# A change to a kernel

A Trainium2 kernel in Tile. Each change is traced through the code before it is run; then its result is given, and at the end why.

## The inputs

From the reference program:

~~~python
D_MODEL = 1024
BATCH = 1
SEQ = 1024
DEPTH = 1
GRID_W = 64
CTX_LEN = 256
D_FOURIER = 256
FOURIER_GROUPS = 4
D_CONV = 256
CONV_WIDTH = 31
N_NA_HEADS = 8
NA_HEAD_DIM = 64
D_NA = N_NA_HEADS * NA_HEAD_DIM
WIN_ROWS = 8
WIN_COLS = 16
QKV_START = D_FOURIER + 2 * D_CONV
KV_START = QKV_START + D_NA
D_IN = QKV_START + 3 * D_NA
D_MIX = D_FOURIER + D_CONV + D_NA
D_FF = 4 * D_MODEL
N_MOD = 6
RMS_EPS = 1e-6
LN_EPS = 1e-5
kernel_name = "hymba_style_fourier_conformer_natten_dit"
_drawn_inputs = setup_inputs
def setup_inputs(seed: int = 0) -> dict:
    key = jax.random.key(seed)
    ks = jax.random.split(key, 24)
    def nrm(k, shape, scale):
        return jax.random.normal(k, shape, jnp.float32) * scale
    return {
        "x": nrm(ks[0], (BATCH, SEQ, D_MODEL), 1.0),
        "c": nrm(ks[1], (BATCH, D_MODEL), 1.0),
        "ctx": nrm(ks[2], (BATCH, CTX_LEN, D_MODEL), 1.0),
        "c_ctx": nrm(ks[3], (D_MODEL,), 1.0),
        "ada_w": nrm(ks[4], (DEPTH, D_MODEL, N_MOD * D_MODEL), D_MODEL ** -0.5),
        "ada_b": nrm(ks[5], (DEPTH, N_MOD * D_MODEL), 0.02),
        "norm1_g": 1.0 + nrm(ks[6], (DEPTH, D_MODEL), 0.05),
        "norm2_g": 1.0 + nrm(ks[7], (DEPTH, D_MODEL), 0.05),
        "w_in": nrm(ks[8], (DEPTH, D_MODEL, D_IN), D_MODEL ** -0.5),
        "w_fourier": nrm(ks[9], (DEPTH, D_FOURIER, D_FOURIER), D_FOURIER ** -0.5),
        "conv_dw_w": nrm(ks[10], (DEPTH, CONV_WIDTH, D_CONV), CONV_WIDTH ** -0.5),
        "conv_dw_b": nrm(ks[11], (DEPTH, D_CONV), 0.02),
        "conv_norm_g": 1.0 + nrm(ks[12], (DEPTH, D_CONV), 0.05),
        "conv_norm_b": nrm(ks[13], (DEPTH, D_CONV), 0.02),
        "conv_pw_w": nrm(ks[14], (DEPTH, D_CONV, D_CONV), D_CONV ** -0.5),
        "conv_pw_b": nrm(ks[15], (DEPTH, D_CONV), 0.02),
        "na_rpb": nrm(ks[16], (DEPTH, N_NA_HEADS, 2 * WIN_ROWS - 1, 2 * WIN_COLS - 1), 0.1),
        "w_out": nrm(ks[17], (DEPTH, D_MIX, D_MODEL), D_MIX ** -0.5),
        "mlp_w1": nrm(ks[18], (DEPTH, D_MODEL, D_FF), D_MODEL ** -0.5),
        "mlp_w2": nrm(ks[19], (DEPTH, D_FF, D_MODEL), D_FF ** -0.5),
        "final_norm_g": 1.0 + nrm(ks[20], (D_MODEL,), 0.05),
    }
def setup_inputs(seed=0):
    import zlib
    import numpy as np
    out = dict(_drawn_inputs(seed))
    spreads = {}
    factors = {'norm1_g': 3.158,
     'conv_dw_b': 8.0,
     'conv_norm_g': 5.448,
     'conv_norm_b': 27.729,
     'conv_pw_b': 21.424,
     'na_rpb': 8.0}
    for name, (base, spread) in spreads.items():
        noise = np.random.default_rng([zlib.crc32(name.encode()), seed]).standard_normal(out[name].shape)
        drawn = base * np.exp(spread * noise) if base else spread * noise
        out[name] = __import__('jax').numpy.asarray(drawn.astype(out[name].dtype))
    for name, factor in factors.items():
        out[name] = (out[name] * factor).astype(out[name].dtype)
    return out
~~~

## The kernel

This version passes the check below.

~~~python
from contextlib import ExitStack
import numpy as np
import concourse.bass as bass
import concourse.tile as tile
from concourse import mybir
from concourse.masks import make_identity
F32 = mybir.dt.float32
F32R = mybir.dt.float32r
BF16 = mybir.dt.bfloat16
AF = mybir.ActivationFunctionType
ALU = mybir.AluOpType
AX = mybir.AxisListType
P = 128
D = 1024
NCB = 8
BIG = 1.0e30
RMS_EPS = 1e-6
LN_EPS = 1e-5
C_CC, C_AB, C_NG, C_DW, C_CV = 0, 16, 64, 80, 142
C_END = 150
def f(ap):
    return ap.bitcast(F32)
class Trunk:
    def __init__(self, ctx, tc, I, out, dbg=None):
        self.tc, self.nc, self.I, self.out = tc, tc.nc, I, out
        self.dbg = dbg or {}
        ep = ctx.enter_context
        self.cp = ep(tc.tile_pool(name="cp", bufs=1))
        self.up = ep(tc.tile_pool(name="up", bufs=20))
        self.p5 = ep(tc.tile_pool(name="p5", bufs=5))
        self.p2 = ep(tc.tile_pool(name="p2", bufs=7))
        self.sp = ep(tc.tile_pool(name="sp", bufs=8))
        self.ps2 = ep(tc.tile_pool(name="ps2", bufs=2, space=bass.MemoryType.PSUM))
        self.ps1 = ep(tc.tile_pool(name="ps1", bufs=2, space=bass.MemoryType.PSUM))
        self.bg = []
    def unit(self, shape, dtype, name):
        return self.up.tile(shape, dtype, tag="u", name=name)
    def t5(self, shape, dtype, name):
        return self.p5.tile(shape, dtype, tag="t5", name=name)
    def t2(self, shape, dtype, name):
        return self.p2.tile(shape, dtype, tag="t2", name=name)
    def s1(self, w, name):
        return self.sp.tile([P, w], F32, tag="s1", name=name, bufs=14)
    def big(self, name):
        return self.ps2.tile([P, 1024], F32, tag="S", name=name)
    def bank(self, name, tag="A"):
        return self.ps1.tile([P, 512], F32, tag=tag, name=name)
    def bankx(self, name):
        self.nb = getattr(self, "nb", 0) + 1
        return self.bank(name, "AO"[self.nb % 2])
    def step(self, budget):
        while self.bg and budget > 0:
            try:
                budget -= next(self.bg[0])
            except StopIteration:
                self.bg.pop(0)
    def drain(self, gen=None):
        while self.bg and (gen is None or gen in self.bg):
            try:
                next(self.bg[0])
            except StopIteration:
                self.bg.pop(0)
    def dump(self, name, ap):
        if name in self.dbg:
            self.nc.sync.dma_start(self.dbg[name], ap)
    def mm3(self, out, lh, ll, rh, rl, start, stop):
        mm = self.nc.tensor.matmul
        mm(out, lh, rh, start=start, stop=False)
        mm(out, lh, rl, start=False, stop=False)
        mm(out, ll, rh, start=False, stop=stop)
    def load_raw(self, src, name):
        raw = self.t5([P, 1024], F32, "raw_" + name)
        self.nc.sync.dma_start(raw, src)
        return raw
    def split(self, raw, name):
        u = self.unit([P, 2, 1024], F32R, "w_" + name)
        self.nc.scalar.copy(u[:, 0], raw)
        self.nc.vector.tensor_sub(u[:, 1], raw, f(u[:, 0]))
        return u
    def load_split(self, src, name):
        return self.split(self.load_raw(src, name), name)
    def rstd(self, ssq, n, eps, name):
        nc = self.nc
        r = self.s1(2, name)
        nc.gpsimd.tensor_scalar(r[:, 0:1], ssq, 1.0 / n, eps, op0=ALU.mult, op1=ALU.add)
        nc.gpsimd.tensor_tensor(r[:, 1:2], r[:, 0:1], self.mhalf, op=ALU.pow)
        return r[:, 1:2]
    def ssq(self, x, name):
        junk = self.t2([P, 1024], BF16, "junk_" + name)
        s = self.s1(1, "ssq_" + name)
        self.nc.scalar.activation(junk, x, AF.Square, accum_out=s)
        return s
    def consts(self):
        nc, I, cp = self.nc, self.I, self.cp
        self.cv = cp.tile([P, C_END], F32, name="cv")
        nc.sync.dma_start(self.cv, I["cv"])
        self.ident = cp.tile([P, P], F32, name="ident")
        make_identity(nc, self.ident)
        self.mhalf = cp.tile([P, 1], F32, name="mhalf")
        nc.gpsimd.memset(self.mhalf, -0.5)
        self.ones = cp.tile([P, P], F32, name="ones")
        nc.gpsimd.memset(self.ones, 1.0)
        cv = self.cv
        self.cc = cp.tile([P, 8, 2], F32, name="cc")
        nc.scalar.activation(self.cc.rearrange("p a b -> p (a b)"), cv[:, C_CC:C_CC + 16], AF.Silu)
        self.cst = self.unit([P, 8, P], F32R, "cst")
        nc.gpsimd.memset(self.cst.bitcast(F32).rearrange("p a b -> p (a b)"), 0.0)
        nc.vector.tensor_copy(self.cst[:, :, 0:2], self.cc)
        nc.vector.tensor_sub(self.cst[:, :, 2:4], self.cc, f(self.cst[:, :, 0:2]))
        self.sel = cp.tile([P, 2], F32, name="sel")
        nc.vector.tensor_add(self.sel, self.ident[:, 0:2], self.ident[:, 2:4])
        self.ab = cv[:, C_AB:C_AB + 48].rearrange("p (j m) -> p j m", m=8)
        self.ng = cv[:, C_NG:C_NG + 16].rearrange("p (j m) -> p j m", m=8)
        self.dw = cv[:, C_DW:C_DW + 62].rearrange("p (t w) -> p t w", w=31)
        self.cvec = cv[:, C_CV:C_CV + 8].rearrange("p (t w) -> p t w", w=4)
        self.ab1 = cp.tile([P, 2, 8], F32, name="ab1")
        nc.vector.tensor_scalar_add(self.ab1[:, 0], self.ab[:, 1], 1.0)
        nc.vector.tensor_scalar_add(self.ab1[:, 1], self.ab[:, 4], 1.0)
        self.G1 = cp.tile([P, 8, 2], F32, name="G1")
        self.SH1 = cp.tile([P, 8, 2], F32, name="SH1")
        self.modc = cp.tile([P, 4, 8], F32, name="modc")
        self.ucol = cp.tile([P, 2, 2], F32, name="ucol")
        self.ufc = cp.tile([P, 2, 2], F32, name="ufc")
    def load_ada(self, s):
        nc = self.nc
        if s % 2 == 0:
            self.ada_raw[s] = [self.t5([P, 1024], F32, f"ada{s}_{r}") for r in range(4)]
        else:
            us = [self.unit([P, 2, 1024], F32, f"ada{s}_{r}") for r in range(2)]
            self.ada_raw[s] = [us[r // 2][:, r % 2] for r in range(4)]
        for r in range(4):
            nc.sync.dma_start(self.ada_raw[s][r], self.I["ada_a"][s, r])
    def split_ada(self, s, r, eng=None):
        nc = self.nc
        raw = self.ada_raw[s][r]
        u = self.unit([P, 2, 1024], F32R, f"adu{s}_{r}")
        nc.scalar.copy(u[:, 0], raw)
        (eng or nc.vector).tensor_sub(u[:, 1], raw, f(u[:, 0]))
        self.ada_u.setdefault(s, []).append(u)
    def mods_mm(self, s):
        nc = self.nc
        us = self.ada_u.pop(s)
        ps = self.bank(f"mr{s}", "O")
        n = 0
        for r in range(4):
            for a in range(2):
                for j in range(2):
                    nc.tensor.matmul(ps, self.cst[:, 2 * r + a, :], us[r][:, j, a * 512:(a + 1) * 512],
                                     start=(n == 0), stop=(n == 15))
                    n += 1
        return ps
    def mods_col(self, s, ps):
        nc = self.nc
        row = self.t2([P, 512], F32, f"mrow{s}")
        nc.scalar.copy(row[0:4], ps[0:4])
        pc = self.bank(f"mc{s}", "O")
        for c in range(4):
            nc.tensor.matmul(pc[:, 2 * c:2 * c + 2], row[0:4, c * P:(c + 1) * P], self.sel[0:4], start=True, stop=True)
        for a in range(2):
            m = 2 * s + a
            nc.vector.tensor_scalar(self.G1[:, m, :], pc[:, 4 + 2 * a:6 + 2 * a], self.ab1[:, 0, m:m + 1],
                                    self.ng[:, 0, m:m + 1], op0=ALU.add, op1=ALU.mult)
            nc.vector.tensor_scalar_add(self.SH1[:, m, :], pc[:, 2 * a:2 * a + 2], self.ab[:, 0, m:m + 1])
    def norm_evac(self, hi, lo, ps, G, SH, n, name, eng=None):
        nc = self.nc
        t = self.t2([P, n], F32, "ne_" + name)
        nc.scalar.activation(hi, ps, AF.Identity, scale=G, bias=SH)
        nc.vector.tensor_scalar(t, ps, G, SH, op0=ALU.mult, op1=ALU.add)
        (eng or nc.vector).tensor_sub(lo, t, f(hi))
    def norm1(self, pieces):
        nc, I = self.nc, self.I
        self.ada_raw, self.ada_u = {}, {}
        self.hn = [None] * 8
        xu = [self.unit([P, 2, 1024], F32, f"x{i}") for i in range(4)]
        def load_x(h):
            for i in range(4 * h, 4 * h + 4):
                nc.sync.dma_start(xu[i // 2][:, i % 2], I["xp"][i])
        def norm_x(lo, hi):
            for i in range(lo, hi):
                xi = xu[i // 2][:, i % 2]
                r = self.rstd(self.ssq(xi, f"x{i}"), D, RMS_EPS, f"rx{i}")
                nc.vector.tensor_scalar_mul(xi, xi, r)
        def tr(m, h):
            if self.hn[m] is None:
                self.hn[m] = self.unit([P, 2, 1024], F32R, f"hn{m}")
            u = self.hn[m]
            tp = self.bankx(f"tp{m}_{h}")
            for q in range(4):
                i = 4 * h + q
                nc.tensor.transpose(tp[:, q * P:(q + 1) * P], xu[i // 2][:, i % 2, m * P:(m + 1) * P], self.ident)
            sl = slice(h * 512, h * 512 + 512)
            self.norm_evac(u[:, 0, sl], u[:, 1, sl], tp, self.G1[:, m, 0:1], self.SH1[:, m, 0:1], 512, f"x{m}_{h}",
                           nc.gpsimd if h else None)
        def mms(m):
            for k in range(len(pieces)):
                for h in range(2):
                    sl = slice(h * 512, h * 512 + 512)
                    self.mm3(accs[k][:, sl], ws[k][:, 0, m * P:(m + 1) * P], ws[k][:, 1, m * P:(m + 1) * P],
                             self.hn[m][:, 0, sl], self.hn[m][:, 1, sl], m == 0, m == 7)
        pool = nc.gpsimd
        self.load_ada(0)
        load_x(0)
        self.load_ada(1)
        for r in range(4):
            self.split_ada(0, r, pool if r % 2 == 0 else None)
        ps = self.mods_mm(0)
        load_x(1)
        norm_x(0, 3)
        self.mods_col(0, ps)
        norm_x(3, 4)
        wr = [self.load_raw(s, f"p{k}") for k, s in enumerate(pieces)]
        self.load_ada(2)
        tr(0, 0)
        self.split_ada(1, 0, pool)
        tr(1, 0)
        for r in range(1, 4):
            self.split_ada(1, r, pool if r % 2 == 0 else None)
        ps = self.mods_mm(1)
        norm_x(4, 8)
        ws = [self.split(x, f"p{k}") for k, x in enumerate(wr)]
        self.mods_col(1, ps)
        self.load_ada(3)
        accs = [self.big(f"acc{k}") for k in range(len(pieces))]
        tr(2, 0), tr(3, 0)
        for m in range(4):
            tr(m, 1)
            self.split_ada(2, m)
        ps = self.mods_mm(2)
        mms(0)
        self.mods_col(2, ps)
        mms(1)
        for k in range(4):
            self.split_ada(3, k)
            tr(4 + k // 2, k % 2)
        ps = self.mods_mm(3)
        mms(2)
        self.mods_col(3, ps)
        mms(3), mms(4)
        for k in range(4):
            tr(6 + k // 2, k % 2)
        for m in range(5, 8):
            mms(m)
        return accs
    def norm_ctx(self):
        nc, I = self.nc, self.I
        xc = self.unit([P, 2, 1024], F32, "xc")
        for i in range(2):
            nc.sync.dma_start(xc[:, i], I["ctxp"][i])
            r = self.rstd(self.ssq(xc[:, i], f"c{i}"), D, RMS_EPS, f"rc{i}")
            nc.vector.tensor_scalar_mul(xc[:, i], xc[:, i], r)
        self.hc = [self.unit([P, 4, 2, 256], F32R, f"hc{g}") for g in range(2)]
        for m2 in range(4):
            tp = self.bankx(f"tpc{m2}")
            for a in range(2):
                for i in range(2):
                    nc.tensor.transpose(tp[:, (2 * a + i) * P:(2 * a + i + 1) * P],
                                        xc[:, i, (2 * m2 + a) * P:(2 * m2 + a + 1) * P], self.ident)
            for a in range(2):
                m = 2 * m2 + a
                u = self.hc[m // 4]
                self.norm_evac(u[:, m % 4, 0], u[:, m % 4, 1], tp[:, a * 256:(a + 1) * 256],
                               self.G1[:, m, 1:2], self.SH1[:, m, 1:2], 256, f"c{m}")
    def gemv_acc(self, j, acc):
        nc = self.nc
        for kt in range(8):
            raw = self.t5([P, 1024], F32, f"gr{j}_{kt}")
            nc.sync.dma_start(raw, self.I["ada_r"][j, kt])
            c = self.cc[:, kt, 0:1]
            if kt == 0:
                nc.vector.tensor_scalar_mul(acc, raw, c)
            else:
                nc.vector.scalar_tensor_tensor(acc, raw, c, acc, op0=ALU.mult, op1=ALU.add)
            yield 1.2
    def gemv(self, j):
        nc = self.nc
        acc = self.t5([P, 1024], F32, f"ga{j}")
        yield from self.gemv_acc(j, acc)
        ps = self.bank(f"gp{j}")
        for m in range(8):
            nc.tensor.matmul(ps[:, m:m + 1], acc[:, m * P:(m + 1) * P], self.ones[:, 0:1], start=True, stop=True)
        if j == 2:
            nc.vector.tensor_add(self.modc[:, j], ps[:, 0:8], self.ab1[:, 1])
            nc.vector.tensor_mul(self.modc[:, j], self.modc[:, j], self.ng[:, 1])
        else:
            nc.vector.tensor_add(self.modc[:, j], ps[:, 0:8], self.ab[:, 2 + j])
        yield 0.3
    def bcast(self, col, name):
        nc = self.nc
        bc = self.t5([P, 1024], F32, name)
        for h in range(2):
            dg = self.t2([P, 512], F32, f"{name}d{h}")
            ps = self.bank(f"{name}p{h}")
            for q in range(4):
                nc.vector.tensor_scalar_mul(dg[:, q * P:(q + 1) * P], self.ident, col[:, 4 * h + q:4 * h + q + 1])
            nc.tensor.matmul(ps, self.ones, dg, start=True, stop=True)
            nc.scalar.copy(bc[:, h * 512:(h + 1) * 512], ps)
        return bc
    def proj(self, w, name, ctx=False):
        lat = self.big("pj_" + name)
        for kt in range(8):
            wh, wl = w[:, 0, kt * P:(kt + 1) * P], w[:, 1, kt * P:(kt + 1) * P]
            hn = self.hn[kt]
            for h in range(2):
                sl = slice(h * 512, h * 512 + 512)
                self.mm3(lat[:, sl], wh, wl, hn[:, 0, sl], hn[:, 1, sl], kt == 0, kt == 7)
        if not ctx:
            return lat
        pc = self.bank("pc_" + name)
        for kt in range(8):
            wh, wl = w[:, 0, kt * P:(kt + 1) * P], w[:, 1, kt * P:(kt + 1) * P]
            hc = self.hc[kt // 4]
            self.mm3(pc[:, 0:256], wh, wl, hc[:, kt % 4, 0], hc[:, kt % 4, 1], kt == 0, kt == 7)
        return lat, pc
    def proj_v(self, wv):
        nc = self.nc
        self.V = [self.unit([P, 4, 512], F32, f"V{g}") for g in range(2)]
        self.kvc = self.unit([P, 2048], F32, "kvc")
        for i in range(10):
            ps = self.bankx(f"pv{i}")
            for kt in range(8):
                if i < 8:
                    a = self.hn[kt]
                    ah, al = a[:, 0, i * P:(i + 1) * P], a[:, 1, i * P:(i + 1) * P]
                else:
                    a = self.hc[kt // 4]
                    ah, al = a[:, kt % 4, 0, (i - 8) * P:(i - 7) * P], a[:, kt % 4, 1, (i - 8) * P:(i - 7) * P]
                w = wv[kt // 2]
                o = (kt % 2) * 512
                self.mm3(ps, ah, al, w[:, 0, o:o + 512], w[:, 1, o:o + 512], kt == 0, kt == 7)
            dst = self.V[i // 4][:, i % 4] if i < 8 else self.kvc[:, 1024 + (i - 8) * 512:1024 + (i - 7) * 512]
            nc.scalar.copy(dst, ps)
            self.step(4.0)
    @staticmethod
    def nat(ap, lo=0):
        return ap.rearrange("p (r c j) -> p c r j", c=8, j=8)
    @staticmethod
    def att(ap):
        return ap.rearrange("p (c r j) -> p c r j", r=16, j=8)
    def glu(self, t, gate, a_acc):
        nc = self.nc
        nc.vector.tensor_mul(self.nat(self.cvv[:, t]), self.att(a_acc), self.att(gate))
    def gate(self, t, acc):
        nc = self.nc
        g = self.t5([P, 1024], F32, f"gate{t}")
        nc.scalar.activation(g, acc, AF.Sigmoid)
        return g
    def conv_taps(self):
        nc = self.nc
        self.cva = self.unit([P, 2, 1024], F32, "cva")
        for t in range(2):
            v, a = self.cvv[:, t], self.cva[:, t]
            nc.vector.tensor_scalar(a, v, self.dw[:, t, 15:16], self.cvec[:, t, 0:1], op0=ALU.mult, op1=ALU.add)
            yield 0.8
            for w in range(31):
                s = w - 15
                if s == 0:
                    continue
                o0, o1 = max(0, -s), 1024 - max(0, s)
                nc.vector.scalar_tensor_tensor(a[:, o0:o1], v[:, o0 + s:o1 + s], self.dw[:, t, w:w + 1], a[:, o0:o1],
                                               op0=ALU.mult, op1=ALU.add)
                yield 1.2
    def conv_ln(self):
        nc = self.nc
        yn = self.unit([P, 8, 256], F32, "yn")
        for i in range(8):
            ps = self.bankx(f"cl{i}")
            for t in range(2):
                nc.tensor.transpose(ps[:, t * P:(t + 1) * P], self.cva[:, t, i * P:(i + 1) * P], self.ident)
            st = self.s1(6, f"st{i}")
            mv = self.s1(2, f"mv{i}")
            nc.vector.bn_stats(st, ps[:, 0:256])
            nc.vector.bn_aggr(mv, st)
            r = self.rstd(mv[:, 1:2], 1.0, LN_EPS, f"rl{i}")
            nc.vector.tensor_scalar(yn[:, i], ps[:, 0:256], mv[:, 0:1], r, op0=ALU.subtract, op1=ALU.mult)
            yield 1
        self.csl = self.unit([P, 2, 1024], F32, "csl")
        for t in range(2):
            for h in range(2):
                ps = self.bankx(f"cb{t}{h}")
                for q in range(4):
                    nc.tensor.transpose(ps[:, q * P:(q + 1) * P], yn[:, 4 * h + q, t * P:(t + 1) * P], self.ident)
                dst = self.csl[:, t].rearrange("p (c r j) -> p r c j", r=16, j=8)[:, 8 * h:8 * h + 8]
                nc.scalar.activation(dst, ps.rearrange("p (r c j) -> p r c j", c=8, j=8), AF.Silu,
                                     scale=self.cvec[:, t, 1:2], bias=self.cvec[:, t, 2:3])
                yield 1
    def mixdst(self, kt, h):
        key = (kt // 2, h)
        if key not in self.mix:
            self.mix[key] = self.unit([P, 2, 2, 512], F32R, f"mx{key[0]}_{h}")
        u = self.mix[key]
        return u[:, kt % 2, 0], u[:, kt % 2, 1]
    def conv_pw(self):
        nc = self.nc
        pw = self.t2([P, 2, 256], F32, "pw")
        nc.sync.dma_start(pw, self.I["pw"])
        for o in range(2):
            for h in range(2):
                ps = self.bankx(f"cp{o}{h}")
                for t in range(2):
                    nc.tensor.matmul(ps, pw[:, t, o * P:(o + 1) * P], self.csl[:, t, h * 512:(h + 1) * 512],
                                     start=(t == 0), stop=(t == 1))
                hi, lo = self.mixdst(2 + o, h)
                b = self.cvec[:, o, 3:4]
                nc.scalar.activation(hi, ps, AF.Identity, bias=b)
                nc.vector.scalar_tensor_tensor(lo, ps, b, f(hi), op0=ALU.add, op1=ALU.subtract)
                yield 1
    def four_fold(self, t, acc):
        nc = self.nc
        if t == 0:
            self.uf = self.unit([P, 2, 1024], F32, "uf")
            self.eo = self.unit([P, 2, 2, 512], F32, "eo")
        u = self.uf[:, t]
        nc.scalar.copy(self.nat(u), self.att(acc))
        e, o = self.eo[:, t, 0], self.eo[:, t, 1]
        rev = u[:, 513:1024][:, ::-1]
        nc.vector.tensor_add(e[:, 1:512], u[:, 1:512], rev)
        nc.vector.tensor_sub(o[:, 1:512], u[:, 1:512], rev)
        nc.vector.tensor_copy(e[:, 0:1], u[:, 0:1])
        nc.vector.memset(o[:, 0:1], 0.0)
        nc.vector.tensor_copy(self.ucol[:, t, 0:1], u[:, 512:513])
        ev = self.s1(2, f"evod{t}")
        nc.vector.reduce_sum(ev, u.rearrange("p (k two) -> p two k", two=2), axis=AX.X)
        nc.vector.tensor_sub(self.ucol[:, t, 1:2], ev[:, 0:1], ev[:, 1:2])
    def four_tabs(self):
        self.tabs = []
        for ch in range(4):
            tb = self.t5([P, 1024], F32, f"tab{ch}")
            self.nc.sync.dma_start(tb, self.I["tab"][ch])
            self.tabs.append(tb)
    def fourier(self):
        nc, I = self.nc, self.I
        dft = self.t2([P, 2, P], F32, "dft")
        nc.sync.dma_start(dft, I["dft"])
        self.ec = self.unit([P, 4, 512], F32, "ec")
        ps = self.bank("fc")
        for t in range(2):
            nc.tensor.matmul(ps[:, 2 * t:2 * t + 2], dft[:, 0], self.ucol[:, t], start=True, stop=True)
        nc.vector.tensor_scalar_mul(self.ufc.rearrange("p a b -> p (a b)"), ps[:, 0:4], 1.0 / 256.0)
        for ch in range(4):
            ps = self.bankx(f"fd{ch}")
            for t in range(2):
                for s in range(2):
                    nc.tensor.matmul(ps[:, s * 256 + t * P:s * 256 + (t + 1) * P],
                                     self.eo[:, t, s, ch * P:(ch + 1) * P], dft[:, s], start=True, stop=True)
            nc.scalar.copy(self.ec[:, ch], ps)
            yield 1
        alt = self.t2([P, 512], F32, "alt")
        nc.sync.dma_start(alt, I["alt"])
        self.ft = self.unit([P, 2, 1024], F32, "ft")
        for t in range(2):
            A, B = self.bank(f"fA{t}", "A"), self.bank(f"fB{t}", "O")
            for s, dst in ((0, A), (1, B)):
                for ch in range(4):
                    nc.tensor.matmul(dst, self.ec[:, ch, s * 256 + t * P:s * 256 + (t + 1) * P],
                                     self.tabs[ch][:, s * 512:(s + 1) * 512], start=(ch == 0), stop=(ch == 3))
            T = self.t2([P, 512], F32, f"fT{t}")
            T2 = self.t2([P, 513], F32, f"fT2{t}")
            nc.vector.scalar_tensor_tensor(T, alt, self.ufc[:, t, 0:1], A, op0=ALU.mult, op1=ALU.add)
            dst = self.ft[:, t].rearrange("p (c r j) -> p r c j", r=16, j=8)
            v = "p (r c j) -> p r c j"
            nc.vector.tensor_sub(dst[:, 0:8], T.rearrange(v, c=8, j=8), B.rearrange(v, c=8, j=8))
            nc.vector.tensor_add(T2[:, 0:512], T, B)
            nc.vector.tensor_copy(T2[:, 512:513], self.ufc[:, t, 1:2])
            nc.vector.tensor_copy(dst[:, 8:16], T2[:, 1:513][:, ::-1].rearrange(v, c=8, j=8))
            yield 1
        wf = self.t2([P, 2, 256], F32, "wf")
        nc.sync.dma_start(wf, I["wf"])
        for o in range(2):
            for h in range(2):
                ps = self.bankx(f"fw{o}{h}")
                for t in range(2):
                    nc.tensor.matmul(ps, wf[:, t, o * P:(o + 1) * P], self.ft[:, t, h * 512:(h + 1) * 512],
                                     start=(t == 0), stop=(t == 1))
                hi, lo = self.mixdst(o, h)
                nc.scalar.copy(hi, ps)
                nc.vector.tensor_sub(lo, ps, f(hi))
                yield 1
    def load_masks(self):
        nc = self.nc
        self.mask = self.cp.tile([P, 2, 384], BF16, name="mask")
        for j in range(2):
            mr = self.t2([P, 384], F32, f"mraw{j}")
            nc.sync.dma_start(mr, self.I["mask"][j])
            nc.gpsimd.tensor_copy(self.mask[:, j], mr)
    def tables(self, h):
        nc = self.nc
        F = self.I["rpb"]
        ft = self.t2([P, 496], F32, f"F{h}")
        nc.sync.dma_start(ft, bass.AP(F.tensor, F.offset + 992 * h, [[31, 16], [1, 8], [1, 496]]))
        ut = self.t5([P, 1280], F32, f"ut{h}")
        nc.gpsimd.memset(ut.rearrange("p (a b) -> p a b", b=640)[:, :, 0:256], 0.0)
        v = ft[:, :]
        rev = bass.AP(v.tensor, v.offset + 15 * 31 + 23, [list(v.ap[0]), [-8, 3], [-31, 16], [-1, 8]])
        for j, o in ((0, 256), (1, 896)):
            nc.vector.tensor_tensor(ut[:, o:o + 384].rearrange("p (d a b) -> p d a b", a=16, b=8),
                                    self.mask[:, j].rearrange("p (d a b) -> p d a b", a=16, b=8), rev, op=ALU.subtract)
        return ut
    def att_s(self, p, cb, h, st):
        nc = self.nc
        qa, ka, kb, uts = st["pair"][p]
        rows = slice(64 * h, 64 * h + 64)
        S = self.big(f"S{p}_{cb}_{h}")
        c0, c1 = max(0, cb - 1), min(7, cb + 1)
        nl = (c1 - c0 + 1) * P
        lo, co = (256, 512) if cb == 0 else (512, 256)
        ks = slice(c0 * P, c0 * P + nl)
        qs = slice(cb * P, (cb + 1) * P)
        mm = nc.tensor.matmul
        mm(S[:, co:co + 256], qa[:, h, qs], kb[:, 1024 + 256 * h:1280 + 256 * h], start=True, stop=False)
        mm(S[:, lo:lo + nl], qa[:, h, qs], ka[:, h, ks], start=True, stop=False)
        mm(S[:, co:co + 256], qa[rows, h, qs], kb[rows, 1536:1792], start=False, stop=True)
        mm(S[:, lo:lo + nl], qa[rows, h, qs], kb[rows, ks], start=False, stop=True)
        n = nl + 256
        uo = 384 if cb == 0 else (0 if cb == 7 else 640)
        pt = self.t2([P, 640], F32, f"P{p}_{cb}_{h}")
        mz = st["z"][(p, cb)]
        nm = self.s1(1, f"nm{p}_{cb}_{h}")
        nc.vector.tensor_tensor_reduce(out=pt[:, 0:n], in0=S[:, 256:256 + n], in1=uts[h][:, uo:uo + n], scale=1.0,
                                       scalar=3.0e38, op0=ALU.add, op1=ALU.min, accum_out=nm)
        nc.scalar.activation(pt[:, 0:n], pt[:, 0:n], AF.Exp, scale=-1.0, bias=nm, accum_out=mz[:, h:h + 1])
        loc = [(c, (lo - 256) // P + c - c0) for c in range(c0, c1 + 1)]
        cx = [(8 + c, (co - 256) // P + c) for c in range(2)]
        st["P"][(p, cb, h)] = (pt, sorted(loc + cx, key=lambda z: z[1]))
    def att_t(self, p, cb, h, st):
        nc = self.nc
        pt, ch = st["P"].pop((p, cb, h))
        n = len(ch)
        sb = self.t2([P, 640], F32, f"PT{p}_{cb}_{h}")
        n0 = 3 if n == 5 else 2
        for part, (a, b) in enumerate(((0, n0), (n0, n))):
            ps = self.bank(f"pt{p}_{cb}_{h}_{part}", "A")
            for i in range(a, b):
                nc.tensor.transpose(ps[:, (i - a) * P:(i - a + 1) * P], pt[:, i * P:(i + 1) * P], self.ident)
            w = (b - a) * P
            if part == 0:
                nc.scalar.copy(sb[:, a * P:b * P], ps[:, 0:w])
            else:
                nc.vector.tensor_copy(sb[:, a * P:b * P], ps[:, 0:w])
        st["T"][(p, cb, h)] = (sb, ch)
    def att_pv(self, p, cb, h, st):
        nc = self.nc
        sb, ch = st["T"].pop((p, cb, h))
        if h == 0:
            st["O"][(p, cb)] = self.bank(f"o{p}_{cb}", "O")
        O = st["O"][(p, cb)]
        fo = p * P + h * 64
        for n, (c, i) in enumerate(ch):
            if c < 8:
                v = self.V[c // 4][:, c % 4, fo:fo + 64]
            else:
                v = self.kvc[:, 1024 + (c - 8) * 512 + fo:1024 + (c - 8) * 512 + fo + 64]
            nc.tensor.matmul(O[:, h * 64:h * 64 + 64], sb[:, i * P:(i + 1) * P], v, start=(n == 0),
                             stop=(n == len(ch) - 1))
        if h == 1:
            mz = st["z"].pop((p, cb))
            nc.vector.reciprocal(mz, mz)
            os = self.sp.tile([P, P], F32, tag="os", name=f"os{p}_{cb}", bufs=2)
            nc.vector.tensor_tensor(os.rearrange("p (h d) -> p h d", h=2),
                                    O[:, 0:P].rearrange("p (h d) -> p h d", h=2),
                                    mz.unsqueeze(2).to_broadcast([P, 2, 64]), op=ALU.mult)
            st["os"][(p, cb)] = os
    def att_o(self, p, cb, st):
        nc = self.nc
        O, os = st["O"].pop((p, cb)), st["os"].pop((p, cb))
        nc.tensor.transpose(O[:, 128:256], os, self.ident)
        hi, lo = self.mixdst(4 + p, cb // 4)
        c = (cb % 4) * P
        nc.scalar.copy(hi[:, c:c + P], O[:, 128:256])
        nc.vector.tensor_sub(lo[:, c:c + P], O[:, 128:256], f(hi[:, c:c + P]))
    def prep(self, p, st):
        nc = self.nc
        q, k = self.q[p // 2][:, p % 2], self.k[p // 2][:, p % 2]
        kc = self.kvc[:, p * 256:(p + 1) * 256]
        qa = self.unit([P, 2, 1024], F32R, f"qa{p}")
        ka = self.unit([P, 2, 1024], F32R, f"ka{p}")
        kb = self.unit([P, 1792], F32R, f"kb{p}")
        uts = [None, None]
        st["pair"][p] = (qa, ka, kb, uts)
        a, b = slice(0, 64), slice(64, 128)
        for h, (x, y) in enumerate(((a, b), (b, a))):
            nc.scalar.activation(qa[x, h], q[x], AF.Copy, scale=-0.125)
            yield 1
            nc.vector.scalar_tensor_tensor(qa[y, h], q[x], -0.125, f(qa[x, h]), op0=ALU.mult, op1=ALU.subtract)
            yield 1
            nc.scalar.copy(ka[x, h], k[x])
            yield 1
            nc.vector.tensor_copy(ka[y, h], f(ka[x, h]))
            yield 1
            nc.vector.tensor_sub(kb[x, 0:1024], k[x], f(ka[x, h]))
            yield 1
            kah = kb[:, 1024 + 256 * h:1280 + 256 * h]
            nc.scalar.copy(kah[x], kc[x])
            nc.vector.tensor_copy(kah[y], f(kah[x]))
            nc.vector.tensor_sub(kb[x, 1536:1792], kc[x], f(kah[x]))
            yield 1
            uts[h] = self.tables(2 * p + h)
            yield 1
    def attention(self, hook):
        st = dict(pair={}, z={}, P={}, T={}, O={}, os={})
        seq = [(p, cb) for p in range(4) for cb in range(8)]
        st0 = self.st0
        st["pair"] = st0["pair"]
        gen = None
        n = len(seq)
        for i in range(n + 3):
            if i < n:
                p, cb = seq[i]
                if cb == 0 and p < 3:
                    gen = self.prep(p + 1, st)
                st["z"][(p, cb)] = self.s1(2, f"z{p}_{cb}")
            for h in range(2):
                if 0 <= i - 1 < n:
                    self.att_t(*seq[i - 1], h, st)
                if i < n:
                    self.att_s(*seq[i], h, st)
                if 0 <= i - 2 < n:
                    self.att_pv(*seq[i - 2], h, st)
                if gen is not None and i < n and (cb < 7 or h == 0):
                    next(gen, None)
            if 0 <= i - 3 < n:
                self.att_o(*seq[i - 3], st)
            if gen is not None and i < n and cb == 7:
                for _ in gen:
                    pass
                gen = None
            hook(i)
    def wout_piece(self, kt):
        nc = self.nc
        raw = self.t5([P, 1024], F32, f"wor{kt}")
        nc.sync.dma_start(raw, self.I["wo"][kt])
        nc.gpsimd.tensor_mul(raw, raw, self.g1b)
        u = self.unit([P, 2, 1024], F32R, f"wo{kt}")
        nc.scalar.copy(u[:, 0], raw)
        nc.vector.tensor_sub(u[:, 1], raw, f(u[:, 0]))
        return u
    def w_out(self):
        nc = self.nc
        self.h = [None] * 4
        wo = self.wo
        def mm(acc, i, kt):
            u = self.mix[(kt // 2, i // 4)]
            c = slice((i % 4) * P, (i % 4 + 1) * P)
            for hh in range(2):
                sl = slice(hh * 512, hh * 512 + 512)
                self.mm3(acc[:, sl], u[:, kt % 2, 0, c], u[:, kt % 2, 1, c], wo[kt][:, 0, sl], wo[kt][:, 1, sl],
                         kt == 0, kt == 7)
        def fin(acc, i):
            xr = self.t5([P, 1024], F32, f"xr{i}")
            nc.sync.dma_start(xr, self.I["xp"][i])
            if i % 2 == 0:
                self.h[i // 2] = self.unit([P, 2, 1024], F32, f"h{i}")
            hi = self.h[i // 2][:, i % 2]
            nc.vector.tensor_add(hi, acc, xr)
        accs = [self.big(f"wa{i}") for i in range(2)]
        for kt in range(8):
            if kt not in wo:
                wo[kt] = self.wout_piece(kt)
            for i in range(2):
                mm(accs[i], i, kt)
        for i in range(2):
            fin(accs[i], i)
        for i in range(2, 8):
            acc = self.big(f"wa{i}")
            for kt in range(8):
                mm(acc, i, kt)
            fin(acc, i)
            self.step(4.0)
            if i == 4:
                self.norm2_tok(0)
    def norm2_tok(self, half):
        nc = self.nc
        hs = []
        for q in range(4):
            i = 4 * half + q
            hi = self.h[i // 2][:, i % 2]
            r = self.rstd(self.ssq(hi, f"h{i}"), D, RMS_EPS, f"rh{i}")
            hr = self.t5([P, 1024], F32, f"hr{i}")
            nc.vector.tensor_scalar_mul(hr, hi, r)
            hs.append(hr)
        self.hrs = getattr(self, "hrs", {})
        self.hrs[half] = hs
    def norm2_t(self, half):
        nc = self.nc
        hs = self.hrs.pop(half)
        for m in range(8):
            key = (half, m // 2)
            if m % 2 == 0:
                self.hn2[key] = self.unit([P, 2, 2, 512], F32R, f"h2_{half}_{m // 2}")
            u = self.hn2[key]
            tp = self.bankx(f"t2{half}_{m}")
            for q in range(4):
                nc.tensor.transpose(tp[:, q * P:(q + 1) * P], hs[q][:, m * P:(m + 1) * P], self.ident)
            self.norm_evac(u[:, m % 2, 0], u[:, m % 2, 1], tp, self.modc[:, 2, m:m + 1], self.modc[:, 1, m:m + 1],
                           512, f"h{half}_{m}")
    def g2_bcast(self):
        nc = self.nc
        acc = self.t5([P, 1024], F32, "ga3")
        yield from self.gemv_acc(3, acc)
        self.g2b = self.t5([P, 1024], F32, "g2b")
        br = self.t5([P, 1024], F32, "g2br")
        nc.sync.dma_start(br, self.I["g2bias"].partition_broadcast(P))
        for h in range(2):
            sl = slice(h * 512, h * 512 + 512)
            ps = self.bankx(f"g2p{h}")
            nc.tensor.matmul(ps, self.ones, acc[:, sl], start=True, stop=True)
            nc.vector.tensor_add(self.g2b[:, sl], br[:, sl], ps)
            yield 1
    def w2_piece(self, j):
        nc = self.nc
        raw = self.t5([P, 1024], F32, f"w2r{j}")
        nc.sync.dma_start(raw, self.I["w2"][j])
        nc.gpsimd.tensor_mul(raw, raw, self.g2b)
        u = self.unit([P, 2, 1024], F32R, f"w2_{j}")
        nc.scalar.copy(u[:, 0], raw)
        nc.vector.tensor_sub(u[:, 1], raw, f(u[:, 0]))
        return u
    def m1_half(self, acc, w, h):
        sl = slice(h * 512, h * 512 + 512)
        for kt in range(8):
            u = self.hn2[(h, kt // 2)]
            self.mm3(acc[:, sl], w[:, 0, kt * P:(kt + 1) * P], w[:, 1, kt * P:(kt + 1) * P],
                     u[:, kt % 2, 0], u[:, kt % 2, 1], kt == 0, kt == 7)
    def m1_evac(self, acc, j):
        nc = self.nc
        u = self.unit([P, 2, 1024], F32R, f"hm{j}")
        r = self.t5([P, 1024], F32, f"rl{j}")
        nc.scalar.activation(r, acc, AF.Relu)
        nc.vector.tensor_mul(r, r, r)
        nc.scalar.copy(u[:, 0], r)
        nc.vector.tensor_sub(u[:, 1], r, f(u[:, 0]))
        return u
    def m2_tile(self, i, hm, w2, last):
        nc = self.nc
        hi = self.h[i // 2][:, i % 2]
        c = slice(i * P, (i + 1) * P)
        for hh in range(2):
            sl = slice(hh * 512, hh * 512 + 512)
            ps = self.bankx(f"m2_{i}_{hh}")
            nb = len(hm)
            for b in range(nb):
                self.mm3(ps, hm[b][:, 0, c], hm[b][:, 1, c], w2[b][:, 0, sl], w2[b][:, 1, sl], b == 0, b == nb - 1)
            nc.vector.tensor_add(hi[:, sl], hi[:, sl], ps)
        if last:
            r = self.rstd(self.ssq(hi, f"f{i}"), D, RMS_EPS, f"rf{i}")
            nc.vector.scalar_tensor_tensor(hi, hi, r, self.fgb, op0=ALU.mult, op1=ALU.mult)
            nc.sync.dma_start(self.out[i], hi)
    def mlp(self):
        nc, I = self.nc, self.I
        NF = 32
        w1 = {}
        w2 = {}
        def pre1(j):
            if j < NF:
                w1[j] = self.load_split(I["w1"][j], f"w1_{j}")
        def pre2(j):
            if j < NF:
                w2[j] = self.w2_piece(j)
        self.hn2 = {}
        self.norm2_t(0)
        pre1(0)
        acc0 = self.big("m1_0")
        self.m1_half(acc0, w1[0], 0)
        self.norm2_tok(1)
        pre1(1)
        acc1 = self.big("m1_1")
        self.m1_half(acc1, w1[1], 0)
        self.norm2_t(1)
        self.g2b = self.bcast(self.modc[:, 3], "g2b")
        hm = {}
        self.m1_half(acc0, w1.pop(0), 1)
        hm[0] = self.m1_evac(acc0, 0)
        pre1(2)
        self.m1_half(acc1, w1.pop(1), 1)
        hm[1] = self.m1_evac(acc1, 1)
        pre2(0)
        pre1(3)
        pre2(1)
        for b in range(NF // 2):
            j = 2 * b + 2
            if j < NF:
                acc = self.big(f"m1_{j}")
                for h in range(2):
                    self.m1_half(acc, w1[j], h)
                w1.pop(j)
                hm[j] = self.m1_evac(acc, j)
                pre1(j + 2)
            if b == NF // 2 - 1:
                self.fgb = self.t5([P, 1024], F32, "fgb")
                nc.sync.dma_start(self.fgb, I["fg"].partition_broadcast(P))
            for i in range(8):
                self.m2_tile(i, [hm[2 * b], hm[2 * b + 1]], [w2[2 * b], w2[2 * b + 1]], b == NF // 2 - 1)
            for d in (hm, w2):
                d.pop(2 * b), d.pop(2 * b + 1)
            if j < NF:
                pre2(j)
                j += 1
                acc = self.big(f"m1_{j}")
                for h in range(2):
                    self.m1_half(acc, w1[j], h)
                w1.pop(j)
                hm[j] = self.m1_evac(acc, j)
                pre1(j + 2)
                pre2(j)
    def build(self):
        nc, I = self.nc, self.I
        self.consts()
        self.mix = {}
        self.wo = {}
        wt = I["w_in"]
        with self.tc.manual_schedule():
            acc = self.norm1([wt[4], wt[5]])
        self.cvv = self.unit([P, 2, 1024], F32, "cvv")
        wa = [self.load_split(wt[2], "a0")]
        g = [self.gate(0, acc[0]), self.gate(1, acc[1])]
        wa.append(self.load_split(wt[3], "a1"))
        self.glu(0, g[0], self.proj(wa[0], "a0"))
        wu = [self.load_split(wt[0], "u0")]
        self.norm_ctx()
        self.glu(1, g[1], self.proj(wa[1], "a1"))
        wu.append(self.load_split(wt[1], "u1"))
        self.bg.append(self.conv_taps())
        wv = []
        for t in range(2):
            self.four_fold(t, self.proj(wu[t], f"u{t}"))
            for s in range(2):
                wv.append(self.load_split(I["w_v"][2 * t + s], f"v{2 * t + s}"))
            self.step(5.0)
        four = self.fourier()
        self.proj_v(wv)
        for j in range(4):
            self.bg.append(self.gemv(j))
        self.k = [self.unit([P, 2, 1024], F32, f"k{g}") for g in range(2)]
        self.q = [None, None]
        seq = [10, 11, 12, 13, 6, 7, 8, 9]
        wq = {0: self.load_split(wt[seq[0]], "s0")}
        for n in range(8):
            if n + 1 < 8:
                wq[n + 1] = self.load_split(wt[seq[n + 1]], f"s{n + 1}")
            if n < 4:
                lat, pc = self.proj(wq.pop(n), f"s{n}", ctx=True)
                nc.scalar.copy(self.k[n // 2][:, n % 2], lat)
                nc.scalar.copy(self.kvc[:, n * 256:(n + 1) * 256], pc[:, 0:256])
            else:
                lat = self.proj(wq.pop(n), f"s{n}")
                m = n - 4
                if m % 2 == 0:
                    self.q[m // 2] = self.unit([P, 2, 1024], F32, f"q{m // 2}")
                nc.scalar.copy(self.q[m // 2][:, m % 2], lat)
            if n in (0, 1):
                next(four), next(four)
            if n == 5:
                while any(getattr(x, "__name__", "") == "conv_taps" for x in self.bg):
                    self.step(0.1)
                cln = self.conv_ln()
            if n in (5, 6):
                for _ in range(4):
                    next(cln)
            if n == 7:
                for _ in range(2):
                    next(cln)
            if n == 6:
                self.drain()
                self.load_masks()
                self.four_tabs()
            self.step(8.0)
        self.st0 = dict(pair={})
        pr = self.prep(0, self.st0)
        def some(k):
            for _ in range(k):
                next(pr, None)
        next(four)
        some(4)
        next(cln), next(cln)
        some(4)
        next(four)
        some(6)
        for _ in self.conv_pw():
            pass
        for _ in four:
            pass
        for _ in pr:
            pass
        self.g1b = None
        def hook(i):
            if i == 26:
                self.g1b = self.bcast(self.modc[:, 0], "g1b")
            if i in (28, 31):
                kt = len(self.wo)
                self.wo[kt] = self.wout_piece(kt)
        self.attention(hook)
        self.w_out()
        self.mlp()
def build(tc, I, out, dbg=None):
    with ExitStack() as ctx:
        Trunk(ctx, tc, I, out, dbg).build()
def layout(x, c, ctx, c_ctx, ada_w, ada_b, norm1_g, norm2_g, w_in, w_fourier, conv_dw_w, conv_dw_b, conv_norm_g,
           conv_norm_b, conv_pw_w, conv_pw_b, na_rpb, w_out, mlp_w1, mlp_w2, final_norm_g):
    A = lambda a: np.asarray(a)
    x, c, ctx, c_ctx, ada_w, ada_b, w_in = A(x)[0], A(c)[0], A(ctx)[0], A(c_ctx), A(ada_w)[0], A(ada_b)[0], A(w_in)[0]
    cols = lambda v: A(v).reshape(-1, 128).T
    o = {}
    o["xp"] = x.reshape(16, 8, 8, 1024).transpose(1, 0, 2, 3).reshape(8, 128, 1024)
    o["ctxp"] = ctx.reshape(2, 128, 1024)
    cc = np.stack([cols(c), cols(c_ctx)], axis=2).reshape(128, 16)
    dw = A(conv_dw_w)[0].reshape(31, 2, 128).transpose(2, 1, 0).reshape(128, 62)
    cvec = np.stack([cols(A(v)[0]) for v in (conv_dw_b, conv_norm_g, conv_norm_b, conv_pw_b)], axis=2).reshape(128, 8)
    o["cv"] = np.concatenate([cc, cols(ada_b), cols(A(norm1_g)[0]), cols(A(norm2_g)[0]), dw, cvec], axis=1)
    o["ada_a"] = ada_w[:, :2048].reshape(4, 2, 128, 2, 4, 256).transpose(4, 0, 2, 1, 3, 5).reshape(4, 4, 128, 1024)
    o["ada_r"] = ada_w[:, 2048:].reshape(8, 128, 4, 1024).transpose(2, 0, 1, 3)
    o["w_in"] = w_in[:, :1792].reshape(8, 128, 14, 128).transpose(2, 1, 0, 3).reshape(14, 128, 1024)
    o["w_v"] = w_in[:, 1792:].reshape(4, 2, 128, 512).transpose(0, 2, 1, 3).reshape(4, 128, 1024)
    o["wf"] = A(w_fourier)[0].reshape(2, 128, 256).transpose(1, 0, 2)
    o["pw"] = A(conv_pw_w)[0].reshape(2, 128, 256).transpose(1, 0, 2)
    rp = np.zeros((8, 31, 31), np.float32)
    rp[:, 8:23] = A(na_rpb)[0][:, ::-1, ::-1]
    o["rpb"] = np.concatenate([rp.reshape(8, 961), np.zeros((8, 31), np.float32)], axis=1)
    o["wo"] = A(w_out)[0].reshape(8, 128, 1024)
    o["w1"] = A(mlp_w1)[0].reshape(8, 128, 32, 128).transpose(2, 1, 0, 3).reshape(32, 128, 1024)
    o["w2"] = A(mlp_w2)[0].reshape(32, 128, 1024)
    o["fg"] = A(final_norm_g)
    o["g2bias"] = ada_b[5 * 1024:]
    i = np.arange(16)
    rs = np.clip(i - 4, 0, 8)
    rv = (i[None] >= rs[:, None]) & (i[None] < rs[:, None] + 8)
    d = np.arange(24)[None] - np.arange(8)[:, None]
    cvd = (d >= 0) & (d < 16)
    mr = np.where(rv, 0.0, BIG)[:, None, None, :, None] + np.zeros((16, 8, 3, 16, 8))
    mi = mr + np.where(cvd, 0.0, BIG).reshape(1, 8, 3, 1, 8)
    o["mask"] = np.stack([mr.reshape(128, 384), mi.reshape(128, 384)]).astype(np.float32)
    k = np.arange(64)
    th = 2 * np.pi * np.outer(k, k) / 64
    z = np.zeros((64, 64))
    o["dft"] = np.stack([np.block([[m, z], [z, m]]) for m in (np.cos(th), np.sin(th))], axis=1).astype(np.float32)
    n = np.arange(512)
    th = 2 * np.pi * (np.outer(n, n) % 1024) / 1024
    tab = np.concatenate([np.cos(th), np.sin(th)], axis=1) / 256.0
    o["tab"] = tab.reshape(4, 128, 1024).astype(np.float32)
    o["alt"] = np.tile(np.array([1.0, -1.0], np.float32), (128, 256))
    return {k_: np.ascontiguousarray(v) for k_, v in o.items()}
def kernel(**inputs):
    import concourse.bacc as bacc
    from concourse.bass_utils import run_bass_kernel_spmd
    arrays = {"in_" + k: v for k, v in layout(**inputs).items()}
    nc = bacc.Bacc("TRN2", target_bir_lowering=False, num_devices=1)
    I = {k[3:]: nc.dram_tensor(k, a.shape, mybir.dt.from_np(a.dtype), kind="ExternalInput").ap()
         for k, a in arrays.items()}
    out = nc.dram_tensor("out_0", (8, 128, 1024), F32, kind="ExternalOutput").ap()
    with tile.TileContext(nc) as tc:
        build(tc, I, out)
    r = run_bass_kernel_spmd(nc, [arrays], core_ids=[0])
    y = np.asarray(r.results[0]["out_0"])
    return y.reshape(8, 16, 8, 1024).transpose(1, 0, 2, 3).reshape(1, 1024, 1024)
~~~

## The check

Each version is built for the chip and then run in the instruction-level simulator with its race detector on. The run must end, and the outputs must be finite and agree with the reference within bounds. A version can fail by a data race, a semaphore race, a deadlock, NaN or inf, wrong values, a read of memory that it has not written, or a refusal by the build. The simulator fills memory that was never written with NaN and refuses most reads of bytes that still belong to an earlier tile. Tile gives a tile its slot at its first write; tiles of one tag take their slots in the order in which the code first writes them, while other ready work may be reordered; a deadlock over slots is found when the kernel is built.

## Change 1, to the kernel above

~~~diff
--- before.py
+++ after.py
@@ -184,62 +184,62 @@
             if self.hn[m] is None:
                 self.hn[m] = self.unit([P, 2, 1024], F32R, f"hn{m}")
             u = self.hn[m]
-            tp = self.bankx(f"tp{m}_{h}")
+            tp = self.bankx(f"tp{m}_{h}") if h else self.bank(f"tp{m}_{h}", "A")
             for q in range(4):
                 i = 4 * h + q
                 nc.tensor.transpose(tp[:, q * P:(q + 1) * P], xu[i // 2][:, i % 2, m * P:(m + 1) * P], self.ident)
             sl = slice(h * 512, h * 512 + 512)
             self.norm_evac(u[:, 0, sl], u[:, 1, sl], tp, self.G1[:, m, 0:1], self.SH1[:, m, 0:1], 512, f"x{m}_{h}",
-                           nc.gpsimd if h else None)
-        def mms(m):
+                           nc.gpsimd if m % 2 else None)
+        def mms(m, h):
+            sl = slice(h * 512, h * 512 + 512)
             for k in range(len(pieces)):
-                for h in range(2):
-                    sl = slice(h * 512, h * 512 + 512)
-                    self.mm3(accs[k][:, sl], ws[k][:, 0, m * P:(m + 1) * P], ws[k][:, 1, m * P:(m + 1) * P],
-                             self.hn[m][:, 0, sl], self.hn[m][:, 1, sl], m == 0, m == 7)
+                self.mm3(accs[k][:, sl], ws[k][:, 0, m * P:(m + 1) * P], ws[k][:, 1, m * P:(m + 1) * P],
+                         self.hn[m][:, 0, sl], self.hn[m][:, 1, sl], m == 0, m == 7)
         pool = nc.gpsimd
         self.load_ada(0)
+        self.load_ada(1)
         load_x(0)
-        self.load_ada(1)
         for r in range(4):
             self.split_ada(0, r, pool if r % 2 == 0 else None)
+        self.load_ada(2)
+        self.load_ada(3)
         ps = self.mods_mm(0)
+        for r in range(4):
+            self.split_ada(1, r, pool if r % 2 == 0 else None)
+        self.mods_col(0, ps)
+        ps = self.mods_mm(1)
+        norm_x(0, 2)
+        self.mods_col(1, ps)
+        norm_x(2, 4)
+        for m in range(4):
+            tr(m, 0)
+        for r in range(4):
+            self.split_ada(2, r, pool if r % 2 == 0 else None)
+        wr = [self.load_raw(s, f"p{k}") for k, s in enumerate(pieces)]
         load_x(1)
-        norm_x(0, 3)
-        self.mods_col(0, ps)
-        norm_x(3, 4)
-        wr = [self.load_raw(s, f"p{k}") for k, s in enumerate(pieces)]
-        self.load_ada(2)
-        tr(0, 0)
-        self.split_ada(1, 0, pool)
-        tr(1, 0)
-        for r in range(1, 4):
-            self.split_ada(1, r, pool if r % 2 == 0 else None)
-        ps = self.mods_mm(1)
+        ps = self.mods_mm(2)
+        for r in range(2):
+            self.split_ada(3, r)
+        self.mods_col(2, ps)
+        tr(4, 0), tr(5, 0)
+        for r in range(2, 4):
+            self.split_ada(3, r)
+        ps = self.mods_mm(3)
+        ws = [self.split(x, f"p{k}") for k, x in enumerate(wr)]
+        accs = [self.big(f"acc{k}") for k in range(len(pieces))]
+        self.mods_col(3, ps)
+        tr(6, 0), tr(7, 0)
+        for m in range(4):
+            mms(m, 0)
         norm_x(4, 8)
-        ws = [self.split(x, f"p{k}") for k, x in enumerate(wr)]
-        self.mods_col(1, ps)
-        self.load_ada(3)
-        accs = [self.big(f"acc{k}") for k in range(len(pieces))]
-        tr(2, 0), tr(3, 0)
-        for m in range(4):
-            tr(m, 1)
-            self.split_ada(2, m)
-        ps = self.mods_mm(2)
-        mms(0)
-        self.mods_col(2, ps)
-        mms(1)
-        for k in range(4):
-            self.split_ada(3, k)
-            tr(4 + k // 2, k % 2)
-        ps = self.mods_mm(3)
-        mms(2)
-        self.mods_col(3, ps)
-        mms(3), mms(4)
-        for k in range(4):
-            tr(6 + k // 2, k % 2)
-        for m in range(5, 8):
-            mms(m)
+        for m in range(4, 8):
+            mms(m, 0)
+            tr(m - 4, 1)
+        for m in range(8):
+            if m + 4 < 8:
+                tr(m + 4, 1)
+            mms(m, 1)
         return accs
     def norm_ctx(self):
         nc, I = self.nc, self.I
~~~

### Trace

1. The diff, hunk by hunk.
   - `tr`: for h=0 the PSUM tile comes from tag "A" only. For h=1 it still comes from `bankx`.
   - `norm_evac` in `tr`: the engine of the last subtract is chosen by `m % 2` instead of by `h`.
   - `mms(m, h)`: the h loop moves out to the caller. It touches `accs[k][:, sl]`, `ws[k]` and `hn[m]`.
   - DMA order: ada0, ada1, x0-3, ada2, ada3, wr, x4-7. Tags t5 (5 slots) and u (20 slots).
   - `mods_mm`/`mods_col` order for s=0..3. Tag "O" (2 slots), `G1`, `SH1`.
   - Splits of ada1, ada2 and ada3 are moved, and some subtracts change engine.
   - The tail: `mms(0..7, 0)`, `norm_x(4, 8)`, `tr(0..7, 1)`, `mms(0..7, 1)`.

2. `tp` for h=0. Each tile is `[P, 512]` F32, 2048 bytes, one bank. Tag "A" has two slots, so `tr(2,0)` takes the bank of `tr(0,0)`. Its readers are the ScalarE `activation` and the VectorE `tensor_scalar` in `norm_evac`, both traced before `tr(2,0)`. Neither depends on a later transpose, so the wait is satisfiable. The four transposes fill columns 0:512, so the readers find every byte written. No bank is added: A 2, O 2 and S 2x2 make 8.

3. `nc.gpsimd if m % 2 else None`. The subtract is `tensor_sub(lo, t, f(hi))`. `t` is a t2 tile in SBUF, `hi` and `lo` are halves of the `hn` unit in SBUF. The Trainium skill's PSUM page says GpSimd cannot touch PSUM. `ps` is read only by ScalarE and VectorE, so the choice is legal for every m. Tile orders `lo` before the matmul that reads `hn[m][:, 1, sl]`.

4. t5, five slots. ada0_0..3 take four. ada2_0 takes the fifth. ada2_1, ada2_2 and ada2_3 need the slots of ada0_0..2, whose readers are in `split_ada(0, r)`, traced before `load_ada(2)`. wr0 takes ada0_3's slot. wr1 needs one more: is anything free? ada2_0's readers are in `split_ada(2, 0)`, and the whole loop over `split_ada(2, r)` stands before `wr = [...]`. That split waits only for ada2's own DMA, earlier on the sync queue. So wr1 waits for work that does not wait for it. `load_x(1)` sits behind wr on the queue, and nothing between needs x4-7. No cycle.

5. u, twenty slots, counted at first writes.
   - cst 1; ada1 raws 3; x0, x1 (the first two `xu`) 5; adu0 four 9; ada3 raws 11; adu1 15 even if nothing is yet free.
   - After `mods_mm(0)`, `mods_mm(1)` and the ada1 splits, live are cst, two x units and two ada3 raws: 5.
   - hn0-3 make 9, adu2 13, the last two x units 15. `mods_mm(2)` frees four: 11.
   - adu3_0,1 make 13, one ada3 raw unit then goes (12), hn4,5 make 14, adu3_2,3 16. Then the other ada3 raw unit goes (15), `mods_mm(3)` frees four and cst: 10.
   - ws two 12, hn6,7 14.
   The peak, with frees taken at their place in program order, is 16. A slower free only delays a write: each reader needed for release is traced earlier than the write that waits.

6. Tag "O" and the mods chain. mr0 takes one bank, mc0 the other. mr1 takes mr0's bank after `nc.scalar.copy(row[0:4], ps[0:4])`, traced in `mods_col(0, ps)`, before `mods_mm(1)`. Is `ps` overwritten before its column step? At each rebinding, `mods_col(s, ps)` has already been called: col0 before mm1, col1 before mm2, col2 before mm3, col3 after mm3. mc1 takes mc0's bank, whose VectorE readers precede. The same pattern runs through mc3.

7. Are `ada_u[s]` lists complete? s=1 gets four in one loop before mm1; s=2 four before mm2; s=3 gets r=0,1, then r=2,3, before mm3. Appends are in r order, and `us[r]` pairs with `cst[:, 2 * r + a]`. The raws of s=3 are unit halves `us[r // 2][:, r % 2]`, loaded by `load_ada(3)` well before.

8. `G1[:, m]` and `SH1[:, m]`: who writes them before `tr(m, 0)`? `mods_col(s)` writes m=2s and 2s+1. tr(0..3,0) follow col0 and col1. tr(4,0), tr(5,0) follow col2. tr(6,0), tr(7,0) follow col3. All are written under the name used.

9. x rows. `tr(m,0)` reads i=0..3; `norm_x(0, 2)` and `norm_x(2, 4)` precede it. `tr(m,1)` reads i=4..7; `norm_x(4, 8)` precedes the first, `tr(0,1)`. A missed scale would give wrong values, but the ranges cover 0..7 exactly once.

10. Accumulation. `accs[k]` is two banks; h picks one. In bank 0, m runs 0,1,2,3, then 4,5,6,7, with start at m=0 and stop at m=7. In bank 1, m runs 0..7 in the last loop. The skill's PSUM page says a starting matmul clears only its own 2 KiB bank, so starting h=1 leaves h=0's sums alone, and the start on `accs[1]` hits other banks. Interleaved transposes go to tags A/O, again other banks.

11. Are both halves of `hn[m]` ready? First trip of the middle loop: m=4 issues `mms(4,0)`, then `tr(0,1)`; m=7 issues `tr(3,1)`. Last loop: m=0 gives `tr(4,1)` then `mms(0,1)`; m=3 gives `tr(7,1)`; `mms(4,1)` to `mms(7,1)` follow with all of hn4-7 written. All eight h=1 transposes appear once. `bankx` is called 8 times rather than 16, an even shift, so its parity afterwards is unchanged. `ws` and `accs` are bound before `mms(0,0)`.

12. Small pools. t2 has seven slots: junk, mrow and ne tiles have readers immediately after their writes, also where GpSimd performs the subtract. s1 has 14, and each `norm_x` row uses two, released by its `tensor_scalar_mul`. On GpSimd's in-order queue, a subtract may wait for a split's DMA, which comes from an earlier queue position and needs no later GpSimd work. The two `rstd` ops are traced as before, with Tile ordering them.

13. Weighing. No step gives a failure. The riskiest new accesses are the wr1 load against five t5 slots, closed by `self.split_ada(2, r, ...)` standing before `wr = [...]`, and the second-half accumulation, closed by `tr(m + 4, 1)` before `mms(m, 1)`. The arithmetic per element keeps its m order. The forecast is a pass, with the remaining doubt on how the manually scheduled block takes its slots.

Verdict before the run: it passes the check (chance of passing: 90 in 100).

### Result

The version passed the check.

## Why change 1 passed

A near version deadlocked:

~~~text
DeadlockException: Deadlock detected!
Tile ada2_1_128 (needed by I-132, InstDMACopy from kernel.py::132) is waiting for a slot of tag 't5' of pool 'p5' (bufs=5); all of that tag's slots are held by ada0_0_109, ada0_1_110, ada0_2_111, ada0_3_112, ada2_0_127.
If the tiles on a line above must be live at the same time, raise bufs= for their tag or give some of them another tag.
  line 948, in kernel: with tile.TileContext(nc) as tc:
~~~

From that version to this one:

~~~diff
--- before.py
+++ after.py
@@ -201,10 +201,8 @@
         self.load_ada(1)
         load_x(0)
+        for r in range(4):
+            self.split_ada(0, r, pool if r % 2 == 0 else None)
         self.load_ada(2)
         self.load_ada(3)
-        wr = [self.load_raw(s, f"p{k}") for k, s in enumerate(pieces)]
-        load_x(1)
-        for r in range(4):
-            self.split_ada(0, r, pool if r % 2 == 0 else None)
         ps = self.mods_mm(0)
         for r in range(4):
@@ -219,4 +217,6 @@
         for r in range(4):
             self.split_ada(2, r, pool if r % 2 == 0 else None)
+        wr = [self.load_raw(s, f"p{k}") for k, s in enumerate(pieces)]
+        load_x(1)
         ps = self.mods_mm(2)
         for r in range(2):
~~~

The most fragile place is tag `t5`, which has five slots. `load_ada(0)` takes four of them and `ada2_0` the fifth, so `ada2_1` to `ada2_3` need slots from `ada0`. In this version, `self.split_ada(0, r, pool if r % 2 == 0 else None)` runs for all four r before `self.load_ada(2)`. The last readers of the `ada0` tiles therefore precede the loads that wait for their slots.

The near version put those splits after `load_ada(2)`, `load_ada(3)`, `wr` and `load_x(1)`. Its message names exactly this state: `ada2_1` waits while `ada0_0` to `ada0_3` and `ada2_0` hold all five slots. The block is built under `manual_schedule()`. The likely reading is that the splits traced later could not be moved ahead of the waiting load.

The second hunk guards the next need. `wr0` takes the slot of `ada0_3`, and `wr1` takes that of `ada2_0`, whose readers are in `split_ada(2, 0)`, now written before `wr`. Moving only the `ada0` splits and leaving `wr` early was not run; by the count, `wr1` would then lack a slot.

The five-slot limit comes from the code. The holders come from the message.

On a chip. No chip run of this version is shown, and a pass in the simulator leaves that open.

The trace in hindsight. The forecast was right. Step 4 decided it: it gives `ada2_1`, `ada2_2` and `ada2_3` the slots of `ada0_0..2`, and finds their readers "traced before `load_ada(2)`". The recount of five slots agrees, as does the unit count in step 5, with a peak of 16 against 20. Step 12 is wrong in two details: the `junk` tiles have no reader and are free after their own write, and the `ssq` tile is released by the first GpSimd operation of `rstd`, not by the `tensor_scalar_mul`. Step 4 says that the split of `ada2_0` waits only for its DMA, but its output also needs a slot of tag `u`, which the count in step 5 leaves free. None of these changes the verdict. Step 13 names the `wr1` load as riskiest; the near run stopped earlier, at `ada2_1`, a place step 4 had also closed. The pass settles the doubt about how the manually scheduled block takes its slots, for the build and the simulator only.

To carry over. When loads are moved earlier in a manually scheduled block, count the tag's slots at each first write, and check that the last readers of the tiles holding them are written before the load that needs a slot.
